# A change to a kernel

A Trainium2 kernel in raw Bass. Each change is traced through the code before it is run; then its result is given, and at the end why.

## The inputs

From the reference program:

~~~python
D_MODEL = 1024
BATCH = 1
SEQ = 128
DEPTH = 2
DEC_BATCH = 1
DEC_SEQ = 512
PAST_LEN = 128
GRID_W = 64
HY_W = D_MODEL // 2
HY_BANDS = 16
HY_FEAT = 1 + 2 * HY_BANDS
HY_HIDDEN = 64
SHORT_CONV = 3
SSM_W = D_MODEL // 2
SSM_HEAD_DIM = 64
SSM_HEADS = SSM_W // SSM_HEAD_DIM
SSM_GROUPS = 2
SSM_STATE = 64
SSM_CHUNK = 128
XBC_W = SSM_W + 2 * SSM_GROUPS * SSM_STATE
N_HEADS = 8
KV_HEADS = 2
HEAD_DIM = 64
Q_PER_KV = N_HEADS // KV_HEADS
ATT_W = N_HEADS * HEAD_DIM
KV_W = KV_HEADS * HEAD_DIM
WINDOW = 128
ATT_BLOCK = 128
BAND = ATT_BLOCK + 2 * WINDOW
ROPE_BASE = 10000.0
N_BRANCH = 3
FFN_HIDDEN = ((8 * D_MODEL + 3 * 256 - 1) // (3 * 256)) * 256
SPLIT_SIZES = (3 * HY_W, SSM_W, XBC_W, 2 * SSM_HEADS, ATT_W, KV_W, KV_W, N_BRANCH * D_MODEL)
SPLIT_IDX = tuple(int(s) for s in np.cumsum(SPLIT_SIZES)[:-1])
N_IN = sum(SPLIT_SIZES)
EPS = 1e-6
kernel_name = 'hybrid_dit_prefix_hyena_ssd_swa_step'
F32 = jnp.float32
~~~

The reference program's inputs, by name, type and shape:

~~~text
x_prompt: float32 [1, 128, 1024]
x_sample: float32 [1, 512, 1024]
c: float32 [1, 1024]
cache_k: float32 [1, 2, 128, 2, 64]
cache_v: float32 [1, 2, 128, 2, 64]
state_ssm: float32 [1, 2, 2, 8, 64, 64]
c_ctx: float32 [1024]
ada_w: float32 [2, 1024, 6144]
ada_b: float32 [2, 6144]
norm_mix_pre: float32 [2, 1024]
norm_mix_post: float32 [2, 1024]
norm_ffn_pre: float32 [2, 1024]
norm_ffn_post: float32 [2, 1024]
w_in: float32 [2, 1024, 6672]
hy_conv_w: float32 [2, 3, 1536]
hy_conv_b: float32 [2, 1536]
hy_w1: float32 [2, 33, 64]
hy_b1: float32 [2, 64]
hy_freq1: float32 [2, 64]
hy_w2: float32 [2, 64, 64]
hy_b2: float32 [2, 64]
hy_freq2: float32 [2, 64]
hy_w3: float32 [2, 64, 2048]
hy_decay: float32 [2, 2048]
hy_bias: float32 [2, 2, 512]
ssm_conv_w: float32 [2, 3, 768]
ssm_conv_b: float32 [2, 768]
ssm_a_log: float32 [2, 2, 8]
ssm_dt_bias: float32 [2, 2, 8]
ssm_d: float32 [2, 2, 8]
ssm_norm: float32 [2, 512]
attn_sink: float32 [2, 8]
hy_proj: float32 [2, 512, 1024]
ssm_proj: float32 [2, 512, 1024]
attn_proj: float32 [2, 512, 1024]
w_out: float32 [2, 1024, 1024]
ffn_w_gate: float32 [2, 1024, 2816]
ffn_w_up: float32 [2, 1024, 2816]
ffn_w_down: float32 [2, 2816, 1024]
~~~

## The kernel

This version passes the check below. Parts that the changes do not touch are left out, as marked.

~~~python
from contextlib import ExitStack
import numpy as np
import concourse.bass as bass
from concourse import mybir
ALU = mybir.AluOpType
ACT = mybir.ActivationFunctionType
F32 = mybir.dt.float32
F32R = mybir.dt.float32r
P = 128
D = 1024
DEPTH = 2
LP, LS = 128, 512
T = LP + LS
NT = T // P
KD = D // P
# ... lines 16 to 35 left out
ADA_HY, ADA_LAST = 3, 4
# ... lines 37 to 42 left out
for _n, _w in (("ident", P), ("ones", P), ("t_le_i", P), ("t_ge_i", P), ("t_gt_j", P), ("t_lt_j", P), ("rotate", P),
# ... lines 44 to 54 left out
def constant_tables():
# ... lines 56 to 61 left out
    put("ones", np.ones((P, P)))
# ... lines 63 to 82 left out
    before = np.where(f >= p, 0.0, NEG)
    after = np.where(f <= p, 0.0, NEG)
# ... lines 85 to 97 left out
    for parity, name in enumerate(("even", "odd")):
# ... lines 99 to 133 left out
def build(nc, A, O, known):
    tiles = ExitStack()
    with tiles:
# ... lines 137 to 141 left out
        def K(name, a=0, b=None, rows=P):
            at, w = CONST[name]
            if at >= N_CONST:
                return arena[0:rows, DFT_AT + at - N_CONST + a:DFT_AT + at - N_CONST + (w if b is None else b)]
            return const[0:rows, at + a:at + (w if b is None else b)]
# ... lines 147 to 153 left out
        hT = tiled(normed, 0, KD)
# ... lines 155 to 157 left out
        modT = sb("modulation", 96)[:, :].rearrange("p (n c) -> p n c", c=2)
# ... lines 159 to 185 left out
        def tokens(s):
            return ps[:, 1024 * s + 512 - T // 2:1024 * s + 512 + T // 2]
# ... lines 188 to 191 left out
        def add_to_residual(dve, Vc, i, src, k, normed_elsewhere=False):
# ... lines 193 to 195 left out
            for c, (lo, hi) in enumerate(((0, LP), (LP, T))):
                Vc(dve.scalar_tensor_tensor(out=xT[:, k, lo:hi], in0=src[:, k, lo:hi], scalar=gain_post[:, i, k, c:c + 1],
                                            in1=xT[:, k, lo:hi], op0=ALU.mult, op1=ALU.add).then_inc(vector_done, 1), "x", i, k)
# ... lines 199 to 271 left out
def layer_body(nc, A, O, known, layer, env):
    K, tiled, xT, hT, ring, pcol, bcol, modT = (env[n] for n in ("K", "tiled", "xT", "hT", "ring", "pcol", "bcol", "modT"))
    scale_pre, gain_post, condT, dt_bias, neg_a = (env[n] for n in ("scale_pre", "gain_post", "condT", "dt_bias", "neg_a"))
    dskip2, dskip, sinks, arena, slot, tokens = (env[n] for n in ("dskip2", "dskip", "sinks", "arena", "slot", "tokens"))
# ... lines 276 to 283 left out
    Tn, Vc, Sc, Gp = (Steps(known.get(e, {})) for e in "TVSG")
# ... lines 285 to 292 left out
    apart = {2: (4 * ADA_FIRST, 4 * ADA_FIRST + QT * ADA_HY, arena[0:2, 18944:18944 + QT * P * ADA_HY]),
             3: (4 * ADA_FIRST + QT * ADA_HY, 48 - QT * ADA_LAST, ring[0:2, RAW * WB:(RAW + 1) * WB]),
             4: (48 - QT * ADA_LAST, 48, arena[0:2, 15360:15360 + QT * P * ADA_LAST])}
    def ffn_row(i, j, n=1):
        lo, _, rows = apart[i]
# ... lines 298 to 395 left out
    def w_in_block(name, kind, lo, cols=QT * P):
# ... lines 397 to 404 left out
    def ada_blocks(lo, hi):
        for j in range(lo, hi):
# ... lines 407 to 411 left out
    ada_blocks(2 * ADA_FIRST + ADA_HY, 24 - ADA_LAST)
# ... lines 413 to 422 left out
    ada_blocks(24 - ADA_LAST, 24)
    for part_at, (f0, nf) in enumerate(FPARTS):
# ... lines 425 to 431 left out
    index = {blk[0]: n for n, blk in enumerate(blocks)}
    split_blocks = [n for n, blk in enumerate(blocks) if blk[1] != "whole"]
    split_index = {blocks[n][0]: m for m, n in enumerate(split_blocks)}
    landed_count, per = [], [0] * RAW
    for n, blk in enumerate(blocks):
# ... lines 437 to 458 left out
    def split_hi(sc, m):
        if m >= len(split_blocks):
            return
        n = split_blocks[m]
        landed(sc, n)
        sc.wait_ge(tensor_done, Tn["used", split_blocks[m - PARTS]] if m >= PARTS else Tn["ada_used", ADA_FIRST - 1])
        if m == split_index["proj", 0, 0]:
            sc.wait_ge(tensor_done, Tn["modT", 3])
        Sc(sc.copy(part_view(m, 0), raw_view(n)).then_inc(scalar_done, 1), "hi", m)
    def split_lo(dve, m):
        if m >= len(split_blocks):
            return
        n = split_blocks[m]
        dve.wait_ge(scalar_done, Sc["hi", m])
        Vc(dve.tensor_tensor(part_view(m, 1), raw_view(n), part_view(m, 0).bitcast(F32), ALU.subtract)
           .then_inc(vector_done, 1), "part", m)
    uses = []
    def take(pe, *name):
        if len(uses) >= 4:
            engine, old = uses[-4]
            if engine == "V":
                pe.wait_ge(vector_done, Vc[old])
            else:
                pe.wait_ge(scalar_done, Sc[old])
        uses.append((name[0], name[1:]))
        s = (len(uses) - 1) % 4
        Tn.named[("slot",) + name[1:]] = s
        return s
    def w_used(*name):
        Tn.named[("used", index[name])] = Tn.count
    def used(*name):
        return Tn.known.get(("slot",) + name, 0)
    HALVES = ((0, T // 2), (T // 2, T))
    def dense(pe, s, w, o, rhs):
        n = len(rhs)
        for k in range(n):
            for lo, hi in HALVES:
                m = pe.matmul(tokens(s)[:, lo:hi], w[:, k, o * P:(o + 1) * P], rhs[k][:, lo:hi], start=k == 0, stop=k == n - 1)
        return m
    def dense_parts(pe, s, w, o, rhs, cols=P, after=None):
        (w_hi, w_lo), (x_hi, x_lo) = w, rhs
        n = len(x_hi)
        for k in range(n):
            if after:
                after(k)
            oc = slice(o * cols, (o + 1) * cols)
            for i, (a, x) in enumerate(((w_hi, x_hi), (w_hi, x_lo), (w_lo, x_hi))):
                for lo, hi in HALVES:
                    m = pe.matmul(tokens(s)[0:cols, lo:hi], a[:, k, oc], x[k][:, lo:hi],
                                  start=k == 0 and i == 0, stop=k == n - 1 and i == 2)
        return m
    def tile_list(t, n=KD):
        return [t[:, k, :] for k in range(n)]
    hk = tile_list(hT)
    h1 = (tile_list(h_hi), tile_list(h_lo[0]))
    h2 = (tile_list(h_hi), tile_list(h_lo[1]))
    def channel_sum(pe, name):
        pe.wait_ge(pool_done, Gp["sq", name])
        s = take(pe, "S", "ln", name)
# ... lines 518 to 523 stand in the diff
            if k > 1:
                pool.wait_ge(pool_done, Gp.count)
            Gp(pool.tensor_tensor(sq_of(name, 0), sq_of(name, 0), sq_of(name, k), ALU.add).then_inc(pool_done, 1),
               "sq", name, k)
        Gp.named[("sq", name)] = Gp.count
    def sq_of(name, k):
        if name == "ssm":
            return squares[k and 1 + k % 2]
        return hT[:, k, :]
    def rstd_of(sc, name, width):
        sc.wait_ge(tensor_done, Tn["sum", name])
        s = used("ln", name)
        Sc(sc.activation(lnvar, tokens(s), ACT.Ln, scale=1.0 / width, bias=K("eps")).then_inc(scalar_done, 1), "ln", name)
        sc.wait_ge(scalar_done, Sc["ln", name])
        Sc(sc.activation(rstd, lnvar, ACT.Exp, scale=-0.5).then_inc(scalar_done, 1), "rstd", name)
    def pre_squares(sc, i, name, after=None):
        for k in range(KD):
            sc.wait_ge(vector_done, Vc["x", 1 - i, k])
            if i == 1 and k == 0:
                sc.wait_ge(tensor_done, Tn["sum", "p1"])
            Sc(sc.activation(hT[:, k, :], xT[:, k, :], ACT.Square).then_inc(scalar_done, 1), "sq", name, k)
            if after:
                after(k)
    def pre_norm(sc, i, name):
        sc.wait_ge(vector_done, Vc["gains", i])
        for k in range(KD):
            sc.wait_ge(vector_done, Vc["xn", name, k])
            for c, (lo, hi) in enumerate(((0, LP), (LP, T))):
                Sc(sc.activation(hT[:, k, lo:hi], hT[:, k, lo:hi], ACT.Identity, scale=scale_pre[:, i, k, c:c + 1],
                                 bias=modT[:, 24 * i + k, c:c + 1]).then_inc(scalar_done, 1), "h", name, k)
            sc.wait_ge(scalar_done, Sc["h", name, k])
            Sc(sc.copy(h_hi[:, k, :], hT[:, k, :]).then_inc(scalar_done, 1), "h_hi", name, k)
    def norm_apply(dve, name):
        dve.wait_ge(scalar_done, Sc["rstd", name])
        for k in range(KD):
            Vc(dve.tensor_tensor(hT[:, k, :], xT[:, k, :], rstd, ALU.mult).then_inc(vector_done, 1), "xn", name, k)
    def normed_low(dve, name):
        for k in range(KD):
            dve.wait_ge(scalar_done, Sc["h_hi", name, k])
            lo = h_lo[0 if name == "n1" else 1]
            Vc(dve.tensor_tensor(lo[:, k, :], hT[:, k, :], h_hi[:, k, :].bitcast(F32), ALU.subtract)
               .then_inc(vector_done, 1), "h_lo", name, k)
    def mixed(sc, i, dst, name):
        for o in range(KD):
            if o % QT == 0 and o < KD - QT:
                split_hi(sc, split_index["out", o // QT] + 1)
            sc.wait_ge(tensor_done, Tn["mix", i, o])
            s = used("mix", i, o)
            Sc(sc.copy(dst[:, o, :], tokens(s)).then_inc(scalar_done, 1))
            Sc(sc.activation(hT[:, o, :], tokens(s), ACT.Square).then_inc(scalar_done, 1), "mix", i, o)
            Sc.named[("sq", name, o)] = Sc.count
        rstd_of(sc, name, D)
    CHAIN = [(0, 0), (0, 1), (1, 0), (4, 1), (2, 0), (3, 1), (3, 0), (2, 1)]
    ADA_AT = [-1, 0, 1, 8, 16]
    assert len(ADA_AT) == 24 - 2 * ADA_FIRST - ADA_HY - ADA_LAST
    SPLIT_AT = ADA_AT[-1] + 1
    UNITS = [(b, t) for b in range(NT) for t in range(4)]
    def key_tiles(b):
        return [0] if b == 0 else [-1] + list(range(max(1, b - 1), min(NT, b + 2)))
    def n_keys(b):
        return len(key_tiles(b))
    with nc.Block() as block:
        @block.tensor
        def _(pe):
            cond = condT[:, :].rearrange("p (c k) -> p k c", c=2)
            def modulation(js):
                for j in js:
                    w = ada_view(j)
                    if j == 0:
                        pe.wait_ge(ada_first_in, 16)
                    else:
                        pe.wait_ge(ada_in[j % ADA_RING], 16 * (j // ADA_RING + 1))
                    s = take(pe, "S", "mrow", j)
                    for k in range(KD):
                        if j == 0 and k == KD // 2:
                            pe.wait_ge(ada_in[0], 16)
                        m = pe.matmul(slot(s)[0:2, 0:512], cond[:, k, :], w[:, k, :], start=k == 0, stop=k == KD - 1)
                    Tn(m.then_inc(tensor_done, 1), "mrow", j)
                    Tn.named[("ada_used", j)] = Tn.count
            def modulation_turned(i, lo, hi):
                pe.wait_ge(scalar_done, Sc["mrow", hi // 4 - 1])
                s = take(pe, "V", "modT", i)
# ... lines 606 to 613 stand in the diff
            pe.transpose(slot(s)[:, 0:N_ROWS], prow[0:N_ROWS, :], K("ident", rows=N_ROWS)[:, 0:N_ROWS])
            Tn(pe.transpose(slot(s)[:, 512:560], brow[0:48, :], K("ident", 0, 48, 48)).then_inc(tensor_done, 1), "pcol")
            modulation_turned(0, 0, 16)
            pe.wait_ge(hidden_in, 16 * 8)
            s = take(pe, "V", "bcol")
            Tn(pe.transpose(slot(s)[:, 0:4], hrow, K("ident", 0, 4, 4)).then_inc(tensor_done, 1), "bcol")
            modulation(range(4, ADA_FIRST))
            modulation_turned(1, 16, 4 * ADA_FIRST)
            def hidden(n, lhs, rhs):
                s = take(pe, "V", "arg", n)
                for lo, hi in HALVES:
                    m = pe.matmul(tokens(s)[0:HID * n, lo:hi], lhs, rhs[:, lo:hi], start=True, stop=True)
                Tn(m.then_inc(tensor_done, 1), "arg", n)
            pe.wait_ge(filt_in, 16 * 5)
            hidden(1, w1sb, feat)
            def h1_tile(k):
                pe.wait_ge(vector_done, Vc["h_lo", "n1", k])
            for o in range(4):
                if o % QT == 0:
                    w = weight_parts(pe, "z", o // QT)
                s = take(pe, "S", "z", o)
                Tn(dense_parts(pe, s, w, o % QT, h1, after=None if o else h1_tile).then_inc(tensor_done, 1), "z", o)
                if o % QT == QT - 1:
                    w_used("z", o // QT)
                if o == 2:
                    pe.wait_ge(scalar_done, Sc["hid", 1])
                    hidden(2, w2_twice, hid1)
            for o in range(6):
                if o % QT == 0:
                    w = weight_parts(pe, "xbc", o // QT)
                s = take(pe, "V", "conv", "xbc", o)
                Tn(dense_parts(pe, s, w, o % QT, h1).then_inc(tensor_done, 1), "conv", "xbc", o)
                if o % QT == QT - 1:
                    w_used("xbc", o // QT)
            w = weight_parts(pe, "dt")
            s = take(pe, "S", "dt_row")
            Tn(dense_parts(pe, s, w, 0, h1, cols=16).then_inc(tensor_done, 1), "dt_row")
            w_used("dt")
            s = take(pe, "V", "dt_tok")
            pe.wait_ge(scalar_done, Sc["dt_row"])
            for c in range(NT):
                m = pe.transpose(slot(s)[:, 16 * c:16 * c + 16], dt_row[:, c * P:(c + 1) * P], K("ident", 0, 16, 16))
            Tn(m.then_inc(tensor_done, 1), "dt_tok")
            pe.wait_ge(state_in, 64)
            s = take(pe, "V", "H0")
            for i in range(8):
                m = pe.transpose(slot(s)[:, 64 * i:64 * i + 64], init_rows[:, 128 * i:128 * (i + 1)], K("ident", 0, 64, 64))
            Tn(m.then_inc(tensor_done, 1), "H0")
            pe.wait_ge(scalar_done, Sc["xbc", 5])
            for c in range(NT):
                s = take(pe, "V", "x_tok", c)
                for o in range(5):
                    m = pe.transpose(slot(s)[:, 128 * o:128 * (o + 1)], xbc[:, o, c * P:(c + 1) * P], K("ident"))
                Tn(m.then_inc(tensor_done, 1), "x_tok", c)
            pe.wait_ge(vector_done, Vc["dA"])
            s = take(pe, "S", "decays")
            for r, tri in enumerate(("t_gt_j", "t_lt_j")):
# ... lines 671 to 673 left out
            for g in range(2):
                for r in range(2):
                    m = pe.matmul(slot(s)[64 * g:64 * g + 64, 512 + 20 * r:532 + 20 * r].rearrange("p (c h) -> p c h", c=NT),
                                  K("ones", 0, 64), dAg[:, :, r, g, :], start=True, stop=True)
            Tn(m.then_inc(tensor_done, 1), "decays")
            def decay_sums(c, r):
                pe.wait_ge(pool_done, Gp["dA_tri", c, r])
                s = take(pe, "S", "seg", c, r)
# ... lines 682 to 685 left out
                if c >= 1:
                    s = take(pe, "S", "acc", c, r)
                    for g in range(2):
                        m = pe.matmul(slot(s)[64 * g:64 * g + 64, 0:512], K("ones", 0, 64),
# ... lines 690 to 700 left out
            for i, (c, r) in enumerate(CHAIN):
# ... lines 702 to 713 left out
            def outputs(c):
                pe.wait_ge(vector_done, Vc["S", c, 1])
# ... lines 716 to 737 left out
            def modulation_ffn(j):
                w = weights(pe, "ada", j)
                s = take(pe, "S", "mrow_ffn", j)
                for k in range(KD):
                    m = pe.matmul(slot(s)[0:2, 0:QT * P], cond[:, k, :], w[:, k, :], start=k == 0, stop=k == KD - 1)
                Tn(m.then_inc(tensor_done, 1), "mrow_ffn", j)
                w_used("ada", j)
            def modulation_ffn_turned(i):
                lo, hi, _ = apart[i]
                pe.wait_ge(scalar_done, Sc["mrow_ffn", hi // QT - 1])
                s = take(pe, "V", "modT", i)
                for j in range(lo, hi):
# ... lines 750 to 794 left out
            def turn(b, o):
                pe.wait_ge(vector_done, Vc["conv4", "hy", 4 * b + o])
                s = take(pe, "S", "turn", b, o)
# ... lines 798 to 803 left out
            for n in range(8):
                hy_project(n)
                if n == 0:
                    channel_sum(pe, "ssm")
# ... lines 808 to 813 left out
            transform("K", 0, fsum, fdif, "S", True)
# ... lines 815 to 842 left out
            transform("K", 1, fsum, fdif, "S", True)
            transform("U", 1, x1_tok, x1_tok, "V", False)
            for j in range(2 * ADA_FIRST, 2 * ADA_FIRST + ADA_HY):
                modulation_ffn(j)
# ... lines 847 to 862 left out
            for o in range(4):
                if o % QT == 0:
                    w = weight_parts(pe, "q", o // QT)
                s = take(pe, "S", "q", o)
# ... lines 867 to 870 left out
            for o, name in enumerate((("q", 4), ("vT",))):
                s = take(pe, "S", *name)
                Tn(dense_parts(pe, s, w, o, h2).then_inc(tensor_done, 1), *name)
            w_used("kv")
            s = take(pe, "S", "v")
# ... lines 876 to 886 left out
            s = take(pe, "S", "kcT")
            pe.transpose(slot(s)[:, 0:P], kc_rows, K("ident"))
            Tn(pe.transpose(slot(s)[:, 512:640], kT[:, 0:P], K("ident")).then_inc(tensor_done, 1), "kcT")
            def scores(n):
                b, t = UNITS[n]
                s = take(pe, "V", "max", n)
                for g in range(2):
# ... lines 894 to 896 left out
                    else:
                        lo, hi = max(1, b - 1), min(NT, b + 2)
                        pe.matmul(slot(s)[:, 512 * g:512 * g + 128], q, kcT[64 * g:64 * g + 64, :], start=True, stop=True)
                        m = pe.matmul(slot(s)[:, 512 * g + 128:512 * g + 128 + (hi - lo) * P], q,
                                      kT[64 * g:64 * g + 64, lo * P:hi * P], start=True, stop=True)
                Tn(m.then_inc(tensor_done, 1), "scores", n)
            def turn_probs(n):
                b, t = UNITS[n]
                pe.wait_ge(vector_done, Vc["probs", n])
                s = take(pe, "S", "PT", n)
                for g in range(2):
                    for j in range(n_keys(b)):
                        m = pe.transpose(slot(s)[:, 512 * g + 128 * j:512 * g + 128 * (j + 1)],
                                         S_sb[n % 3][:, g, 128 * j:128 * (j + 1)], K("ident"))
                Tn(m.then_inc(tensor_done, 1), "PT", n)
            def values(n):
                b, t = UNITS[n]
                pe.wait_ge(scalar_done, Sc["PT", n])
                s = take(pe, "V", "att", n)
                kt = key_tiles(b)
                for j, c in enumerate(kt):
                    v = v_ctx if c < 0 else v_att[:, c, :]
                    for g in range(2):
                        m = pe.matmul(slot(s)[64 * g:64 * g + 64, 0:128], v[:, 64 * g:64 * g + 64],
                                      PT_sb[n % 3][:, g, 128 * j:128 * (j + 1)], start=j == 0, stop=j == len(kt) - 1)
                Tn(m.then_inc(tensor_done, 1), "att", n)
            if -1 in ADA_AT:
                modulation_ffn(2 * ADA_FIRST + ADA_HY)
            pe.wait_ge(vector_done, Vc["rope", 4])
            pe.wait_ge(scalar_done, Sc["kcT"])
            for n in range(len(UNITS) + 3):
                if n < len(UNITS):
                    scores(n)
                if 2 <= n < len(UNITS) + 2:
                    turn_probs(n - 2)
                if n >= 3:
                    values(n - 3)
                if n in ADA_AT:
                    modulation_ffn(2 * ADA_FIRST + ADA_HY + ADA_AT.index(n))
            modulation_ffn_turned(3)
            for b in range(3):
                for oq in range(4):
                    w = weight_parts(pe, "gate", oq, b)
                    for o in range(QT):
                        s = take(pe, "S", "gate", oq, b, o)
                        Tn(dense_parts(pe, s, w, o, h2).then_inc(tensor_done, 1), "gate", oq, b, o)
                    w_used("gate", oq, b)
                    w = weight_parts(pe, "proj", oq, b)
                    for o in range(QT):
                        s = take(pe, "V", "proj", oq, b, o)
                        Tn(dense_parts(pe, s, w, o, (y_hi[b], tile_list(y_lo[b], 4)),
                                       after=None if oq or o else lambda k: pe.wait_ge(vector_done, Vc["y_lo", b, k]))
                           .then_inc(tensor_done, 1), "proj", oq, b, o)
                    w_used("proj", oq, b)
            for o in range(KD):
                if o % QT == 0:
                    w = weight_parts(pe, "out", o // QT)
                s = take(pe, "S", "mix", 0, o)
                Tn(dense_parts(pe, s, w, o % QT, (m_hi, tile_list(m_lo)),
                               after=None if o else lambda k: pe.wait_ge(vector_done, Vc["m_lo", k]))
                   .then_inc(tensor_done, 1), "mix", 0, o)
# ... lines 958 to 967 stand in the diff
                        w = weight_parts(pe, "up", u, j)
                        for o in range(QT):
                            s = take(pe, "SV"[u], name, QT * j + o)
                            Tn(dense_parts(pe, s, w, o, h2, after=h2_tile("n2") if u == j == o == 0 else None)
                               .then_inc(tensor_done, 1), name, QT * j + o)
                        w_used("up", u, j)
                for o in range(KD):
                    if o % QT == 0:
                        w = weight_parts(pe, "down", i, o // QT)
                    s = take(pe, "V" if i else "S", "down", i, o)
                    Tn(dense_parts(pe, s, w, o % QT, (tile_list(a_hi, nf), tile_list(a_lo, nf)),
                                   after=None if o else lambda k: pe.wait_ge(vector_done, Vc["a_lo", f0 + k]))
                       .then_inc(tensor_done, 1), "down", i, o)
                    if o % QT == QT - 1:
                        w_used("down", i, o // QT)
            channel_sum(pe, "p2")
        @block.vector
        def _(dve):
            for k in range(KD):
                add_to_residual(dve, Vc, 1, mix2, k)
            norm_apply(dve, "n1")
            dve.wait_ge(tensor_done, Tn["pcol"])
            s = used("pcol")
            Vc(dve.tensor_copy(pcol[:, :], slot(s)[:, 0:N_ROWS]).then_inc(vector_done, 1))
            Vc(dve.tensor_copy(bcol[:, 0:48], slot(s)[:, 512:560]).then_inc(vector_done, 1), "pcol")
            def modulation(i, lo, hi):
                dve.wait_ge(tensor_done, Tn["modT", i])
                dve.wait_ge(vector_done, Vc["pcol"])
                b = bcol[:, lo:hi].unsqueeze(2).broadcast_to([P, hi - lo, 2])
                got = slot(used("modT", i))[:, 2 * lo:2 * hi].rearrange("p (n c) -> p n c", c=2)
                Vc(dve.tensor_tensor(modT[:, lo:hi, :], got, b, ALU.add).then_inc(vector_done, 1), "modT", i)
                dve.wait_ge(vector_done, Vc["modT", i])
            def pre_gain(i):
                pre = row(("mix_pre", "ffn_pre")[i], 0, 8).unsqueeze(2).broadcast_to([P, 8, 2])
                Vc(dve.scalar_tensor_tensor(out=scale_pre[:, i], in0=modT[:, 24 * i + 8:24 * i + 16, :], scalar=1.0, in1=pre,
                                            op0=ALU.add, op1=ALU.mult).then_inc(vector_done, 1), "gains", i)
            modulation(0, 0, 16)
            pre_gain(0)
            dve.wait_ge(tensor_done, Tn["bcol"])
            Vc(dve.tensor_copy(bcol[:, 48:52], slot(used("bcol"))[:, 0:4]).then_inc(vector_done, 1), "bcol")
            normed_low(dve, "n1")
            dve.wait_ge(rowvec_in, 16 * 4)
            for e in range(2):
                half = slice(64 * e, 64 * e + 64)
                Vc(dve.tensor_tensor(dskip[half, :], dskip2[half, e:8:2], dskip2[half, 8 + e:16:2], ALU.add)
                   .then_inc(vector_done, 1), "dskip")
            dve.wait_ge(scalar_done, Sc["exp_a"])
            Vc(dve.tensor_scalar(neg_a[:, :], neg_a[:, :], -1.0, None, ALU.mult).then_inc(vector_done, 1), "neg_a")
            def post_gain(i):
                post = row(("mix_post", "ffn_post")[i], 0, 8).unsqueeze(2).broadcast_to([P, 8, 2])
                Vc(dve.tensor_tensor(gain_post[:, i], modT[:, 24 * i + 16:24 * i + 24, :], post, ALU.mult)
                   .then_inc(vector_done, 1), "gain_post", i)
            modulation(1, 16, 4 * ADA_FIRST)
            post_gain(0)
            def arg(n):
# ... lines 1023 to 1025 left out
                Vc(dve.tensor_scalar(h, tokens(used("arg", n))[0:n_rows, :], b, fr, ALU.add, ALU.mult)
                   .then_inc(vector_done, 1))
                big = 1.5 * 2.0 ** 23
                hi = float(np.float32(6.28125))
                lo = float(np.float32(TWO_PI - hi))
# ... lines 1031 to 1035 left out
                for part_ in (hi, lo):
# ... lines 1037 to 1046 left out
            def conv(kind, o, dst, name):
                dve.wait_ge(tensor_done, Tn["conv", kind, o])
                src = tokens(used("conv", kind, o))
# ... lines 1050 to 1053 left out
                for lo, hi in ((0, LP), (LP, T)):
                    dve.wait_ge(vector_done, Vc.count)
                    Vc(dve.scalar_tensor_tensor(out=dst[:, lo + 1:hi], in0=src[:, lo:hi - 1], scalar=w[0],
                                                in1=dst[:, lo + 1:hi], op0=ALU.mult, op1=ALU.add).then_inc(vector_done, 1))
                    dve.wait_ge(vector_done, Vc.count)
                    Vc(dve.scalar_tensor_tensor(out=dst[:, lo:hi - 1], in0=src[:, lo + 1:hi], scalar=w[2],
                                                in1=dst[:, lo:hi - 1], op0=ALU.mult, op1=ALU.add).then_inc(vector_done, 1))
# ... lines 1061 to 1109 left out
            def masked_scores(c):
                dve.wait_ge(tensor_done, Tn["G", c])
                s = used("G", c)
                for r, tri in enumerate(("t_le_i", "t_ge_i")):
# ... lines 1114 to 1121 left out
            def decayed_scores(c):
                for r in range(2):
# ... lines 1124 to 1129 left out
                    for g in range(2):
                        ev = E_seg[c % 2][:, r, 512 * g:512 * g + 512].rearrange("p (h n) -> p h n", h=4)
                        Vc(dve.tensor_tensor(ev, ev, G_tri[c % 2][:, r, g, :].unsqueeze(1).broadcast_to([P, 4, P]), ALU.mult)
                           .then_inc(vector_done, 1), "S", c, r)
# ... lines 1134 to 1143 left out
            for i, (c, r) in enumerate(CHAIN):
# ... lines 1145 to 1197 left out
            def spectrum(i):
                def op(out, a, b, how, *name):
                    Vc(dve.tensor_tensor(out, a, b, how).then_inc(vector_done, 1), *name)
                def complex_product(yr, ys, ur, us, kr, ks, *name):
                    op(yr, ur, kr, ALU.mult)
                    op(prod_a, us, ks, ALU.mult)
                    op(ys, ur, ks, ALU.mult)
# ... lines 1205 to 1265 left out
            modulation(2, *apart[2][0:2])
# ... lines 1267 to 1320 left out
            modulation(3, *apart[3][0:2])
# ... lines 1322 to 1335 left out
            for b in range(3):
                for oq in range(4):
                    split_lo(dve, split_index["gate", oq, b] + 1)
                    split_lo(dve, split_index["proj", oq, b] + 1)
                    for o in range(QT):
# ... lines 1341 to 1353 left out
                        Vc(dve.tensor_tensor(dst, sig[g % 3], tokens(used("proj", oq, b, o)), ALU.mult)
# ... lines 1355 to 1369 left out
            modulation(4, *apart[4][0:2])
            pre_gain(1)
            post_gain(1)
            norm_apply(dve, "n2")
            normed_low(dve, "n2")
# ... lines 1375 to 1379 left out
            for i, (f0, nf) in enumerate(FPARTS):
                for j in range(f0 // QT, (f0 + nf) // QT):
                    split_lo(dve, split_index["up", 0, j] + 1)
                    split_lo(dve, split_index["up", 1, j] + 1)
                    for f in range(QT * j, QT * (j + 1)):
                        dve.wait_ge(tensor_done, Tn["fup", f])
                        dve.wait_ge(scalar_done, Sc["fgate", f])
                        Vc(dve.tensor_tensor(act[f % 2], ffn_gate[f % 4], tokens(used("fup", f)), ALU.mult)
# ... lines 1388 to 1390 left out
                for o in range(KD):
                    if o % QT == 0:
                        split_lo(dve, split_index["down", i, o // QT] + 1)
                    if i:
                        dve.wait_ge(tensor_done, Tn["down", i, o])
                        dve.wait_ge(vector_done, Vc["down", i - 1, o]) if i > 1 else dve.wait_ge(scalar_done, Sc["down", 0, o])
                        Vc(dve.tensor_tensor(mix2[:, o, :], mix2[:, o, :], tokens(used("down", i, o)), ALU.add)
                           .then_inc(vector_done, 1), "down", i, o)
        @block.scalar
        def _(sc):
# ... lines 1401 to 1404 left out
            pre_squares(sc, 0, "n1")
            mrows(range(2))
            rstd_of(sc, "n1", D)
            mrows(range(2, 4))
            pre_norm(sc, 0, "n1")
# ... lines 1410 to 1413 left out
            for o in range(4):
# ... lines 1415 to 1417 left out
                Sc(sc.activation(zg[:, o, :], tokens(used("z", o)), ACT.Silu).then_inc(scalar_done, 1), "z", o)
# ... lines 1419 to 1427 left out
            Sc(sc.copy(dt_row, tokens(used("dt_row"))[0:16, :]).then_inc(scalar_done, 1), "dt_row")
# ... lines 1429 to 1452 left out
            for o in range(4):
                sc.wait_ge(vector_done, Vc["yz", o])
                if o == 3:
                    sc.wait_ge(pool_done, Gp["sq", "ssm", 1])
                Sc(sc.activation(sq_of("ssm", o), zg[:, o, :], ACT.Square).then_inc(scalar_done, 1), "sq", "ssm", o)
# ... lines 1458 to 1469 left out
                sc.wait_ge(tensor_done, Tn["K", i, "p"])
# ... lines 1471 to 1481 left out
                        sc.wait_ge(tensor_done, Tn["K", i, a, kind])
# ... lines 1483 to 1523 left out
            for k in range(KD):
                Sc(sc.copy(h_hi[:, k, :], hT[:, k, :]).then_inc(scalar_done, 1), "h_hi", "att", k)
            for o in range(5):
# ... lines 1527 to 1529 left out
                Sc(sc.copy(qT[:, o, :] if o < 4 else kT, tokens(used("q", o))).then_inc(scalar_done, 1), "q", o)
            sc.wait_ge(tensor_done, Tn["vT"])
            Sc(sc.copy(vT, tokens(used("vT"))).then_inc(scalar_done, 1), "vT")
# ... lines 1533 to 1571 left out
                    sc.wait_ge(vector_done, Vc["probs", len(UNITS) - 1])
                    sc.wait_ge(tensor_done, Tn["att", len(UNITS) - 1])
                if b == 2:
                    sc.wait_ge(tensor_done, Tn["proj", 3, 0, 1])
                    sc.wait_ge(vector_done, Vc["att", len(UNITS) - 1])
                for k in range(4):
                    Sc(sc.copy(y_hi[b][k], (hyY, ssmY, attY)[b][:, k, :]).then_inc(scalar_done, 1), "y_hi", b, k)
            branch_high(0)
            order = [(oq, b, o) for b in range(3) for oq in range(4) for o in range(QT)]
            for g, (oq, b, o) in enumerate(order):
                if o == 0:
                    split_hi(sc, split_index["gate", oq, b] + 1)
                sc.wait_ge(tensor_done, Tn["gate", oq, b, o])
                if g >= 3:
                    sc.wait_ge(vector_done, Vc[("proj",) + order[g - 3]])
                Sc(sc.activation(sig[g % 3], tokens(used("gate", oq, b, o)), ACT.Sigmoid)
                   .then_inc(scalar_done, 1), "gate", oq, b, o)
                if o == QT - 1:
                    split_hi(sc, split_index["proj", oq, b] + 1)
                    if oq == 0 and b < 2:
                        branch_high(b + 1)
                    if b == 2 and oq:
                        merged_high(oq - 1)
            merged_high(3)
            mixed(sc, 0, mix, "p1")
            def last_mrows(k):
                for j in range(ADA_LAST):
                    if k == min(KD - 1, 2 * j + 1):
                        mrow_of_ffn(4, 24 - ADA_LAST + j)
            pre_squares(sc, 1, "n2", last_mrows)
            split_hi(sc, split_index["up", 0, 0])
            rstd_of(sc, "n2", D)
            pre_norm(sc, 1, "n2")
            for i, (f0, nf) in enumerate(FPARTS):
                for j in range(f0 // QT, (f0 + nf) // QT):
                    split_hi(sc, split_index["up", 0, j] + 1)
                    for f in range(QT * j, QT * (j + 1)):
                        sc.wait_ge(tensor_done, Tn["fgate", f])
                        if f >= 4:
                            sc.wait_ge(vector_done, Vc["fup", f - 4])
                        Sc(sc.activation(ffn_gate[f % 4], tokens(used("fgate", f)), ACT.Silu)
                           .then_inc(scalar_done, 1), "fgate", f)
                    split_hi(sc, split_index["up", 1, j] + 1)
                    for f in range(QT * j, QT * (j + 1)):
                        sc.wait_ge(vector_done, Vc["fup", f])
                        Sc(sc.copy(a_hi[:, f - f0, :], act[f % 2]).then_inc(scalar_done, 1), "a_hi", f)
                for o in range(KD):
                    if o % QT == 0:
                        split_hi(sc, split_index["down", i, o // QT] + 1)
                    if i == 0:
                        sc.wait_ge(tensor_done, Tn["down", i, o])
                        Sc(sc.copy(mix2[:, o, :], tokens(used("down", i, o))).then_inc(scalar_done, 1), "down", i, o)
                    elif i == len(FPARTS) - 1:
                        sc.wait_ge(vector_done, Vc["down", i, o])
                        Sc(sc.activation(hT[:, o, :], mix2[:, o, :], ACT.Square).then_inc(scalar_done, 1), "sq", "p2", o)
# ... lines 1627 to 1633 stand in the diff
                    if c >= 1:
                        pool.wait_ge(tensor_done, Tn["acc", c - 1, r] if c > 1 else Tn["seg", 0, r])
                    tri = K(("t_le_i", "t_ge_i")[r]).unsqueeze(1).broadcast_to([P, HEADS, P])
                    d = dA[:, c, 8 * r:8 * r + 8].unsqueeze(2).broadcast_to([P, HEADS, P])
                    Gp(pool.tensor_tensor(dA_tri[:, r, :].rearrange("p (h n) -> p h n", h=HEADS), tri, d, ALU.mult)
                       .then_inc(pool_done, 1), "dA_tri", c, r)
            add_squares(pool, "ssm", 4)
            def mirrored(even, odd, mirror, sign):
                a, b = (even, odd) if sign > 0 else (odd, even)
                Gp(pool.tensor_tensor(mirror, a, b, ALU.subtract).then_inc(pool_done, 1))
                pool.wait_ge(pool_done, Gp.count)
                Gp(pool.tensor_tensor(even, even, odd, ALU.add).then_inc(pool_done, 1))
            for i in range(2):
                for a in range(2):
                    pool.wait_ge(scalar_done, Sc["K", i, a, "sin"])
                    mirrored(Kr[:, 1 + a, :], T_c, Kr[:, 3 + a, :], 1)
                    mirrored(Ks[:, 1 + a, :], T_s, Ks[:, 3 + a, :], -1)
                    Gp.named[("K", i, a)] = Gp.count
                def op(out, a, b, how):
                    Gp(pool.tensor_tensor(out, a, b, how).then_inc(pool_done, 1), "Y_mid", i)
                for a in range(2):
                    pool.wait_ge(vector_done, Vc["Y", i, a])
                    mirrored(Yr[:, 1 + a, :], T_c, Yr[:, 3 + a, :], 1)
                    Gp(pool.tensor_tensor(Ys[:, 3 + a, :], Ys[:, 1 + a, :], T_s, ALU.add).then_inc(pool_done, 1))
                    pool.wait_ge(pool_done, Gp.count)
                    Gp(pool.tensor_tensor(Ys[:, 1 + a, :], Ys[:, 1 + a, :], T_s, ALU.subtract).then_inc(pool_done, 1), "Y", i, a)
                    if a == 0:
                        pool.wait_ge(scalar_done, Sc["Kn", i, "mid"])
                        pool.wait_ge(scalar_done, Sc["U_odd", i, 0])
                        mid = U_mid, U_odd[0][1][0:1, :]
                        op(mid_a, mid[0], K_mid[0], ALU.mult)
                        op(mid_b, mid[1], K_mid[1], ALU.mult)
                        pool.wait_ge(pool_done, Gp.count)
                        op(Ys[0:1, 1, :], mid_a, mid_b, ALU.subtract)
                        pool.wait_ge(pool_done, Gp.count)
                        op(mid_a, mid[0], K_mid[1], ALU.mult)
                        op(mid_b, mid[1], K_mid[0], ALU.mult)
                        pool.wait_ge(pool_done, Gp.count)
                        op(Ys[0:1, 3, :], mid_a, mid_b, ALU.add)
            i = 0
            for b in (1, 2):
                for oq in range(4):
                    for o in range(QT):
                        m = QT * oq + o
                        pool.wait_ge(vector_done, Vc["proj", oq, b, o])
                        if b == 2:
                            pool.wait_ge(pool_done, Gp["merged", m, 1])
                        Gp(pool.tensor_tensor(merged[:, m, :], merged[:, m, :], part[i % 2], ALU.add).then_inc(pool_done, 1), "part", i)
                        Gp.named[("merged", m, b)] = Gp.count
                        i += 1
            add_squares(pool, "p1", KD)
# ... lines 1685 to 1692 stand in the diff
            def ada_load(j):
                if j >= ADA_RING:
                    sp.wait_ge(tensor_done, Tn["ada_used", j - ADA_RING])
                view, src = ada_view(j), k_major(ada, 512 * j, 512)
                if j == 0:
                    sp.dma_start(view[:, 0:KD // 2, :], src[:, 0:KD // 2, :]).then_inc(ada_first_in, 16)
                    view, src = view[:, KD // 2:, :], src[:, KD // 2:, :]
                sp.dma_start(view, src).then_inc(ada_in[j % ADA_RING], 16)
            for j in range(2):
                ada_load(j)
            for name, src in (("mix_pre", "norm_mix_pre"), ("mix_post", "norm_mix_post"), ("ffn_pre", "norm_ffn_pre"),
                              ("ffn_post", "norm_ffn_post"), ("hy_b", "hy_conv_b"), ("ssm_b", "ssm_conv_b"), ("ssm_norm", "ssm_norm")):
                at, w = ROWS[name]
                sp.dma_start(prow[at:at + w, :], A[src][l].rearrange("(k p) -> k p", p=P)).then_inc(rows_in, 16)
            for name, src in (("hy_w", "hy_conv_w"), ("ssm_w", "ssm_conv_w")):
                at, w = ROWS[name]
                sp.dma_start(prow[at:at + w, :], A[src][l].rearrange("j (k p) -> (j k) p", p=P)).then_inc(rows_in, 16)
            sp.dma_start(brow[0:48, :], A["ada_b"][l].rearrange("(k p) -> k p", p=P)).then_inc(rows_in, 16)
            for j, src in enumerate(("hy_b1", "hy_freq1", "hy_b2", "hy_freq2")):
                for twice in range(2):
                    sp.dma_start(hrow[j:j + 1, HID * twice:HID * twice + HID], A[src][l].unsqueeze(0)).then_inc(hidden_in, 16)
            sp.dma_start(dt_bias[:, :], A["ssm_dt_bias"][l].rearrange("r h -> (r h)").partition_broadcast(P)).then_inc(rowvec_in, 16)
            sp.dma_start(neg_a[:, :], A["ssm_a_log"][l].rearrange("r h -> (r h)").partition_broadcast(P)).then_inc(rowvec_in, 16)
            sp.dma_start(sinks[:, :], A["attn_sink"][l].partition_broadcast(P)).then_inc(rowvec_in, 16)
            sp.dma_start(dskip2[:, :], A["ssm_d"][l].rearrange("r h -> (r h)").partition_broadcast(P)).then_inc(rowvec_in, 16)
            for r in range(2):
                for g in range(2):
                    sp.dma_start(init_rows[:, 512 * r:512 * r + 512].rearrange("p (h g n) -> p h g n", h=4, g=2)[:, :, g, :],
                                   A["state_ssm"][0, l, r, 4 * g:4 * g + 4].rearrange("h p n -> p h n")).then_inc(state_in, 16)
            sp.dma_start(w1sb, A["hy_w1"][l]).then_inc(filt_in, 16)
            for twice in range(2):
                sp.dma_start(w2_twice[:, HID * twice:HID * twice + HID], A["hy_w2"][l]).then_inc(filt_in, 16)
            sp.dma_start(feat, A["feat"]).then_inc(filt_in, 16)
            sp.dma_start(bias_row, A["hy_bias"][l][0:1, :]).then_inc(filt_in, 16)
            def filter_loads(i):
                for r in range(2):
                    sp.dma_start(w3[i][HID * r:HID * r + HID, :],
                                 A["hy_w3"][l][:, 1024 * i + 512 * r:1024 * i + 512 * r + 512]).then_inc(w3_in, 16)
                    src = A["hy_decay"][l][1024 * i + 512 * r:1024 * i + 512 * r + 512]
                    sp.dma_start(decay[i][:, r, :], src.partition_broadcast(P)).then_inc(decay_in, 16)
            def beside(name):
                if name == ("hy", 0):
                    sp.wait_ge(tensor_done, Tn["dt_row"])
                    filter_loads(0)
                    filter_loads(1)
                    sp.dma_start(arena[:, DFT_AT:DFT_AT + N_DFT], A["consts"][:, N_CONST:N_CONST + N_DFT]).then_inc(dft_in, 16)
                elif name == ("hy", 2):
                    sp.wait_ge(vector_done, Vc["end_rows"])
                    for r in range(2):
                        for g in range(2):
                            sp.dma_start(O["new_ssm"][0, l, r, 4 * g:4 * g + 4].rearrange("h p n -> p h n"),
                                         end_rows[:, 512 * r:512 * r + 512].rearrange("p (h g n) -> p h g n", h=4, g=2)[:, :, g, :]
                                         ).then_inc(state_out, 16)
                elif name == ("hy", 4):
                    sp.wait_ge(vector_done, Vc["bias", 0, 1])
                    sp.dma_start(bias_row, A["hy_bias"][l][1:2, :]).then_inc(filt_in, 16)
# ... lines 1749 to 1758 left out
            for n, (name, kind, k, cols, src) in enumerate(blocks):
# ... lines 1760 to 1783 left out
    return {"T": Tn.named, "V": Vc.named, "S": Sc.named, "G": Gp.named}
# ... lines 1785 to 1807 left out
~~~

## The check

Each version is built for the chip and then run in the instruction-level simulator with its race detector on. The run must end, and the outputs must be finite and agree with the reference within bounds. A version can fail by a data race, a semaphore race, a deadlock, NaN or inf, wrong values, a read of memory that it has not written, or a refusal by the build. The simulator fills memory that was never written with NaN and refuses most reads of bytes that still belong to an earlier tile.

## Change 1, to the kernel above

~~~diff
--- before.py
+++ after.py
@@ -518,6 +518,13 @@
         for lo, hi in HALVES:
             m = pe.matmul(tokens(s)[:, lo:hi], K("ones"), sq_of(name, 0)[:, lo:hi], start=True, stop=True)
         Tn(m.then_inc(tensor_done, 1), "sum", name)
+    def residual_sum(pe, name, s, ks):
+        for k in ks:
+            pe.wait_ge(scalar_done, Sc["sq", name, k])
+            for lo, hi in HALVES:
+                m = pe.matmul(tokens(s)[:, lo:hi], K("ones"), hT[:, k, lo:hi], start=k == 0, stop=k == KD - 1)
+        if KD - 1 in ks:
+            Tn(m.then_inc(tensor_done, 1), "sum", name)
     def add_squares(pool, name, n):
         for k in range(1, n):
             pool.wait_ge(scalar_done, Sc["sq", name, k])
@@ -606,8 +613,11 @@
                 for j in range(lo, hi):
                     m = pe.transpose(slot(s)[:, 2 * j:2 * j + 2], mrow[:, j * P:(j + 1) * P], K("ident", 0, 2, 2))
                 Tn(m.then_inc(tensor_done, 1), "modT", i)
-            modulation(range(2))
-            channel_sum(pe, "n1")
+            modulation(range(1))
+            sum_slot = take(pe, "S", "ln", "n1")
+            residual_sum(pe, "n1", sum_slot, range(0, 4))
+            modulation(range(1, 2))
+            residual_sum(pe, "n1", sum_slot, range(4, KD))
             modulation(range(2, 4))
             pe.wait_ge(rows_in, 16 * 10)
             s = take(pe, "V", "pcol")
@@ -958,10 +968,11 @@
                 if o % QT == QT - 1:
                     w_used("out", o // QT)
             channel_sum(pe, "p1")
-            for j in range(24 - ADA_LAST, 24):
+            sum_slot = take(pe, "S", "ln", "n2")
+            for i, j in enumerate(range(24 - ADA_LAST, 24)):
                 modulation_ffn(j)
+                residual_sum(pe, "n2", sum_slot, range(2 * i, KD if j == 23 else 2 * i + 2))
             modulation_ffn_turned(4)
-            channel_sum(pe, "n2")
             for i, (f0, nf) in enumerate(FPARTS):
                 for j in range(f0 // QT, (f0 + nf) // QT):
                     for u, name in enumerate(("fgate", "fup")):
@@ -1627,7 +1638,6 @@
             rstd_of(sc, "p2", D)
         @block.gpsimd
         def _(pool):
-            add_squares(pool, "n1", KD)
             pool.wait_ge(vector_done, Vc["dA"])
             for c in range(NT):
                 for r in range(2):
@@ -1685,8 +1695,7 @@
             pool.wait_ge(scalar_done, Sc["rstd", "p1"])
             for k in range(1, KD, 2):
                 Gp(pool.tensor_tensor(mix[:, k, :], mix[:, k, :], rstd, ALU.mult).then_inc(pool_done, 1), "normed", k)
-            for name in ("n2", "p2"):
-                add_squares(pool, name, KD)
+            add_squares(pool, "p2", KD)
         @block.sync
         def _(sp):
             l = layer
~~~

### Trace

1. The hunks in order.
 - `residual_sum(pe, name, s, ks)` is added. It waits `scalar_done` for each `("sq", name, k)`, multiplies `K("ones")` by `hT[:, k, lo:hi]` into `tokens(s)`, and posts `("sum", name)` on the trip that holds k = 7.
 - The n1 head of the PE block becomes modulation 0, take of `("ln","n1")`, k 0 to 3, modulation 1, k 4 to 7.
 - The n2 section takes `("ln","n2")` right after `channel_sum(pe, "p1")`. It then alternates `modulation_ffn(20..23)` with pairs of k, and the late `channel_sum(pe, "n2")` is removed.
 - Pool loses `add_squares` for n1 and n2. `add_squares` for p2 stays.

2. Operands. `channel_sum` multiplies `K("ones")` by `sq_of(name, 0)`, which is `hT[:, 0, :]` for any name but "ssm". The new matmul uses the same tensors and widths with k running over 8 tiles. `pre_squares` writes each `hT[:, k, :]` and names it `("sq", name, k)`, so every tile has a writer that is waited for before the read. `tokens(s)` spans columns 1024s+192 to 1024s+832, so the halves are 192..511 in the slot's first bank and 512..831 in its second. Each half is 320 columns, inside one bank. This is legal for the engine.

3. Accumulation. For k = 0, `start=True` is issued once per half. For k = 1..6 neither flag is set, and k = 7 carries stop. Could the modulation matmuls placed between pieces clear the bits? The Trainium skill's PSUM page says that a first matmul clears only its own 2 KiB bank on the quadrants written. `mrow 1` goes to another slot, hence other banks. The sum over all 8 tiles and 128 partitions equals the old Pool sum followed by one ones-matmul, up to rounding. No fault here.

4. n1 slots. The takes are: mrow 0 slot 0, ln n1 slot 1, mrow 1 slot 2, mrow 2 slot 3, mrow 3 slot 0 (waits `Sc["mrow",0]`), pcol slot 1 (waits `Sc["ln","n1"]`), modT 0 slot 2 (waits `Sc["mrow",1]`). Scalar runs `pre_squares`, `mrows(range(2))`, `rstd_of`, `mrows(range(2, 4))`. PE posts mrow 0, needs squares 0 to 3, posts mrow 1, needs squares 4 to 7, and posts the sum. Scalar's squares wait only on `Vc["x", 1, k]` and come before its mrow copies. So PE reaches the sum, and scalar reaches ln before PE needs it at pcol. There is no cycle.

5. n1 overwrite of the squares. `norm_apply` writes `hT[:, k, :]` after waiting `Sc["rstd","n1"]`. That follows `Tn["sum","n1"]`, which is attached to the last matmul. The TensorE page says that matmuls complete in program order, so all eight reads are over. The removed Pool pass also wrote hT tile 0, and its wait chain went through the sum. With the pass gone, no reader is left on Pool for n1. This place closes.

6. n2 write side. `pre_squares(sc, 1, "n2", last_mrows)` waits `Tn["sum","p1"]` at k = 0 before overwriting hT. Pool's p1 sums ended before that matmul through `channel_sum`'s wait on `Gp["sq","p1"]`. This one is closed as well.

7. n2 slots. `take` looks at `uses[-4]` before appending, and the new entry gets that entry's slot. Let ln p1 have slot a. With `ADA_LAST` = 4 the loop is j = 20, 21, 22, 23, and each `modulation_ffn` makes one take. In order:
 - ln p1: slot a
 - ln n2: slot a+1
 - mrow_ffn 20: slot a+2
 - mrow_ffn 21: slot a+3
 - mrow_ffn 22: slot a, `uses[-4]` = ln p1, waits `Sc["ln","p1"]`
 - mrow_ffn 23: slot a+1, list tail is ln n2, 20, 21, 22, so `uses[-4]` = ln n2, waits `Sc["ln","n2"]`

8. Is the wait for mrow_ffn 22 harmless? `Sc["ln","p1"]` comes from `rstd_of` inside `mixed`, which needs only `Tn["sum","p1"]`, already issued. It passes.

9. Can `Sc["ln","n2"]` ever be reached while PE stands in `take` for j = 23? That increment is in `rstd_of(sc, "n2", D)`, behind `sc.wait_ge(tensor_done, Tn["sum", name])`. `Tn["sum","n2"]` is posted by `residual_sum` only when `KD - 1 in ks`. Trip i = 0 gives range(0, 2), i = 1 gives (2, 4), i = 2 gives (4, 6), and i = 3 gives range(6, 8) since j == 23. So the sum comes from the last trip, after `modulation_ffn(23)` on the same in-order PE stream. PE waits for ln n2, ln n2 waits for the sum, and the sum stands behind PE's wait.

10. Does another path release it? Scalar is held even earlier. `last_mrows` at k = 7 calls `mrow_of_ffn(4, 23)`, whose copied row is posted by the matmul that PE has not started, and only afterwards does `rstd_of` come. `scalar_done` is a running count named by `Sc`. Could other scalar work raise it past the ln count? Scalar's stream is itself in order and every later increment lies behind ln n2, so the value cannot be met early. The old order took ln n2 after all four mrows and modT 4, so its slot was not reclaimed before its sum. The moved take is what closes the cycle.

11. Remaining n2 points. `modulation_ffn_turned(4)` and the FFN matmuls lie behind the stall. DVE cannot get past `modulation(4, ...)`, which waits for `Tn["modT", 4]`, and Pool waits in p2 for scalar squares, so nobody else moves PE. Pool's removed n2 work gave no wait that PE needs here. Whether omitted lines still name `("sq", "n2")` on Pool cannot be told, and the verdict does not need it.

12. Weighing. The n1 half and its accumulation show no fault, and no race was found before the stall. The n2 half stops in the first layer on every schedule: PE at the fourth `mrow_ffn` take, scalar at mrow_ffn 23. The forecast is a deadlock.

Verdict before the run: it deadlocks (chance of passing: 2 in 100).

### Result

The version deadlocked.

~~~text
DeadlockException: Deadlock detected!
simulate(): machine quiescent with 43 timeline(s) still parked — deadlock:
  core 0 I-10477: parked on SemWait { wait: SyncWait { sync_type: semaphore, id: 100, ant_name: Some("tensor_done"), wait_mode: sem_ge_imm, wait_value: Some(277), wait_reg: None }, receive_overhead_ns: 8 }
  core 0 I-10940: parked on SemWait { wait: SyncWait { sync_type: semaphore, id: 102, ant_name: Some("scalar_done"), wait_mode: sem_ge_imm, wait_value: Some(474), wait_reg: None }, receive_overhead_ns: 35 }
  core 0 I-11632: parked on SemWait { wait: SyncWait { sync_type: semaphore, id: 100, ant_name: Some("tensor_done"), wait_mode: sem_ge_imm, wait_value: Some(277), wait_reg: None }, receive_overhead_ns: 0 }
  core 0 I-4813: parked on SemWait { wait: SyncWait { sync_type: semaphore, id: 102, ant_name: Some("scalar_done"), wait_mode: sem_ge_imm, wait_value: Some(364), wait_reg: None }, receive_overhead_ns: 29 }
[cut]
~~~

## Trying a fix

Step 9 found this cycle. `scalar_done` 364 is likely PE's wait for `Sc["ln", "n2"]`, and `tensor_done` 277 the count of `mrow_ffn` 23. The message names no engines and is cut. The slot must be taken after `modulation_ffn(20)`, so that row 23 reclaims row 20's slot.

~~~diff
--- before.py
+++ after.py
@@ -969,7 +969,8 @@
                     w_used("out", o // QT)
             channel_sum(pe, "p1")
-            sum_slot = take(pe, "S", "ln", "n2")
             for i, j in enumerate(range(24 - ADA_LAST, 24)):
                 modulation_ffn(j)
+                if i == 0:
+                    sum_slot = take(pe, "S", "ln", "n2")
                 residual_sum(pe, "n2", sum_slot, range(2 * i, KD if j == 23 else 2 * i + 2))
             modulation_ffn_turned(4)
~~~

With the take moved, row 22 waits for ln p1 and row 23 for the copy of row 20, which scalar makes at k = 1. The first later take that needs ln n2 is modT 4, after the sum is posted. The sum stays in banks of its own. The remaining risk is an ordering in left-out lines that rested on the removed Pool passes. It looks small, since the x steps likely order the `rstd` readers. A pass is expected. Chance of passing: 89 in 100.

The patched version passed the check.

The run confirms that moving the take ends the deadlock and that the check finds nothing behind it; the patched version was not run on a chip. The patch cures the cycle and keeps the interleaved sums. It gives up having modT 4 free of the norm: its take now waits for `Sc["ln", "n2"]`. Taking the slot after `modulation_ffn(21)`, with the first `residual_sum` moved behind it, would by the same slot count also break the cycle. That the x steps order the `rstd` readers rests on left-out lines.

## Why change 1 failed

The rule is in `take`: a new user of a slot waits for the consumer of `uses[-4]`. A slot kept open for later writes therefore allows at most three further takes before its last write is posted. Before the change, `channel_sum` took the slot and posted the sum with no take in between. A chip would hang too: the Trainium skill's page on debugging hangs lists an unsatisfiable set of semaphore waits as a cause (not run).

The trace in hindsight. Steps 7 and 9 decided it, and they hold: the slot walk puts ln n2 at `uses[-4]` for mrow_ffn 23, and the sum is posted only in range(6, 8). Step 10 places ScalarE's stop earlier, at row 23, which fits the two printed timelines parked on one `tensor_done` value. The result prints no operation names, so that match is likely only. The n1 reordering that steps 3 to 5 cleared stands unchanged in the patched version, whose pass supports that clearance in the simulator. The take count assumes that the left-out helper `weights` makes no take, and the place where ScalarE stops rests on the left-out `mrow_of_ffn`.

To carry over. When a ring slot is taken earlier and kept open across other takes, count the takes made before its last write is posted; here the fourth take after it waits for a consumer that needs that write.
